# A change to a kernel

A Trainium2 kernel in Tile. Each change is traced through the code before it is run; then its result is given, and at the end why.

## The reference

~~~python
import math
import jax, jax.numpy as jnp
from jax import lax
import numpy as np
D_MODEL = 1024
BATCH = 1
SEQ = 2048
DEPTH = 1
GRID_W = 64
ROPE_THETA = 10000.0
Q_BLOCK = 128
EPS = 1e-6
MLA_HEADS = 8
Q_LORA = 384
KV_LORA = 256
MLA_NOPE = 64
MLA_ROPE = 32
MLA_V = 64
MLA_QK = MLA_NOPE + MLA_ROPE
GQA_HEADS = 8
GQA_KV_HEADS = 2
GQA_HD = 64
IN_SPLITS = (Q_LORA, KV_LORA, MLA_ROPE, GQA_HEADS * GQA_HD, GQA_KV_HEADS * GQA_HD, GQA_KV_HEADS * GQA_HD)
IN_WIDTH = sum(IN_SPLITS)
MLA_OUT = MLA_HEADS * MLA_V
GQA_OUT = GQA_HEADS * GQA_HD
MIX_WIDTH = MLA_OUT + GQA_OUT
D_FF = int(math.ceil((8 * D_MODEL / 3) / 256) * 256)
kernel_name = "hybrid_mla_gqa_axial_encoder_block"
def rmsnorm(x, g):
    xf = x.astype(jnp.float32)
    y = xf * lax.rsqrt(jnp.mean(xf * xf, axis=-1, keepdims=True) + EPS)
    return (y * g.astype(jnp.float32)).astype(x.dtype)
def axial_angles(rows, d_rot):
    d_ax = d_rot // 2
    inv = ROPE_THETA ** (-(jnp.arange(0, d_ax, 2, dtype=jnp.float32) / d_ax))
    row = jnp.repeat(jnp.arange(rows, dtype=jnp.float32), GRID_W)
    col = jnp.tile(jnp.arange(GRID_W, dtype=jnp.float32), rows)
    return row[:, None] * inv[None, :], col[:, None] * inv[None, :]
def rotate(x, ang):
    n = x.shape[-1] // 2
    c = jnp.cos(ang)[:, None, :].astype(x.dtype)
    s = jnp.sin(ang)[:, None, :].astype(x.dtype)
    x1, x2 = x[..., :n], x[..., n:]
    return jnp.concatenate([x1 * c - x2 * s, x1 * s + x2 * c], axis=-1)
def axial_rope(x, ang_r, ang_c):
    d_ax = x.shape[-1] // 2
    return jnp.concatenate([rotate(x[..., :d_ax], ang_r), rotate(x[..., d_ax:], ang_c)], axis=-1)
def blocked_attention(q, k, v, scale):
    B, S, H, D = q.shape
    Hk = k.shape[2]
    G = H // Hk
    Dv = v.shape[-1]
    nb = S // Q_BLOCK
    kf = k.astype(jnp.float32)
    vf = v.astype(jnp.float32)
    qb = q.reshape(B, nb, Q_BLOCK, Hk, G, D).transpose(1, 0, 3, 4, 2, 5)
    def one_block(qblk):
        s = jnp.einsum('bkgqd,bskd->bkgqs', qblk.astype(jnp.float32), kf) * scale
        p = jax.nn.softmax(s, axis=-1)
        return jnp.einsum('bkgqs,bskd->bkgqd', p, vf)
    o = lax.map(one_block, qb)
    o = o.transpose(1, 0, 4, 2, 3, 5).reshape(B, S, H * Dv)
    return o.astype(q.dtype)
def setup_inputs(seed: int = 0) -> dict:
    key = jax.random.key(seed)
    ks = jax.random.split(key, 20)
    L = DEPTH
    def w(k, shape, fan_in):
        return jax.random.normal(k, shape, jnp.float32) * (fan_in ** -0.5)
    def gain(k, n):
        return 1.0 + 0.02 * jax.random.normal(k, (L, n), jnp.float32)
    return {
        "x": jax.random.normal(ks[0], (BATCH, SEQ, D_MODEL), jnp.float32),
        "norm1_g": gain(ks[1], D_MODEL),
        "w_in": w(ks[2], (L, D_MODEL, IN_WIDTH), D_MODEL),
        "q_a_norm_g": gain(ks[3], Q_LORA),
        "w_q_b": w(ks[4], (L, Q_LORA, MLA_HEADS * MLA_QK), Q_LORA),
        "kv_a_norm_g": gain(ks[5], KV_LORA),
        "w_kv_b": w(ks[6], (L, KV_LORA, MLA_HEADS * (MLA_NOPE + MLA_V)), KV_LORA),
        "mla_q_norm_g": gain(ks[7], MLA_QK),
        "mla_k_norm_g": gain(ks[8], MLA_QK),
        "gqa_q_norm_g": gain(ks[9], GQA_HD),
        "gqa_k_norm_g": gain(ks[10], GQA_HD),
        "mla_out_norm_g": gain(ks[11], MLA_OUT),
        "gqa_out_norm_g": gain(ks[12], GQA_OUT),
        "w_o": w(ks[13], (L, MIX_WIDTH, D_MODEL), MIX_WIDTH),
        "norm2_g": gain(ks[14], D_MODEL),
        "w_gate": w(ks[15], (L, D_MODEL, D_FF), D_MODEL),
        "w_up": w(ks[16], (L, D_MODEL, D_FF), D_MODEL),
        "w_down": w(ks[17], (L, D_FF, D_MODEL), D_FF),
    }
def reference(x, norm1_g, w_in, q_a_norm_g, w_q_b, kv_a_norm_g, w_kv_b,
              mla_q_norm_g, mla_k_norm_g, gqa_q_norm_g, gqa_k_norm_g,
              mla_out_norm_g, gqa_out_norm_g, w_o, norm2_g, w_gate, w_up, w_down):
    B, S, _ = x.shape
    rows = S // GRID_W
    ang_r_mla, ang_c_mla = axial_angles(rows, MLA_ROPE)
    ang_r_gqa, ang_c_gqa = axial_angles(rows, GQA_HD)
    offsets = list(np.cumsum(IN_SPLITS)[:-1])
    for l in range(DEPTH):
        h = rmsnorm(x, norm1_g[l])
        p = h @ w_in[l]
        cq, ckv, kpe, gq, gk, gv = jnp.split(p, offsets, axis=-1)
        cq = rmsnorm(cq, q_a_norm_g[l])
        q_a = (cq @ w_q_b[l]).reshape(B, S, MLA_HEADS, MLA_QK)
        ckv = rmsnorm(ckv, kv_a_norm_g[l])
        kv = (ckv @ w_kv_b[l]).reshape(B, S, MLA_HEADS, MLA_NOPE + MLA_V)
        k_nope, v_a = kv[..., :MLA_NOPE], kv[..., MLA_NOPE:]
        k_pe = jnp.broadcast_to(kpe[:, :, None, :], (B, S, MLA_HEADS, MLA_ROPE))
        k_a = jnp.concatenate([k_nope, k_pe], axis=-1)
        q_a = rmsnorm(q_a, mla_q_norm_g[l])
        k_a = rmsnorm(k_a, mla_k_norm_g[l])
        q_a = jnp.concatenate([q_a[..., :MLA_NOPE], axial_rope(q_a[..., MLA_NOPE:], ang_r_mla, ang_c_mla)], axis=-1)
        k_a = jnp.concatenate([k_a[..., :MLA_NOPE], axial_rope(k_a[..., MLA_NOPE:], ang_r_mla, ang_c_mla)], axis=-1)
        o_a = blocked_attention(q_a, k_a, v_a, MLA_QK ** -0.5)
        q_b = rmsnorm(gq.reshape(B, S, GQA_HEADS, GQA_HD), gqa_q_norm_g[l])
        k_b = rmsnorm(gk.reshape(B, S, GQA_KV_HEADS, GQA_HD), gqa_k_norm_g[l])
        v_b = gv.reshape(B, S, GQA_KV_HEADS, GQA_HD)
        q_b = axial_rope(q_b, ang_r_gqa, ang_c_gqa)
        k_b = axial_rope(k_b, ang_r_gqa, ang_c_gqa)
        o_b = blocked_attention(q_b, k_b, v_b, GQA_HD ** -0.5)
        mixed = jnp.concatenate([rmsnorm(o_a, mla_out_norm_g[l]), rmsnorm(o_b, gqa_out_norm_g[l])], axis=-1)
        x = x + mixed @ w_o[l]
        h2 = rmsnorm(x, norm2_g[l])
        x = x + (jax.nn.silu(h2 @ w_gate[l]) * (h2 @ w_up[l])) @ w_down[l]
    return x
_drawn_inputs = setup_inputs
def setup_inputs(seed=0):
    import zlib
    import numpy as np
    out = dict(_drawn_inputs(seed))
    spreads = {}
    factors = {'q_a_norm_g': 5.767,
     'kv_a_norm_g': 2.945,
     'mla_q_norm_g': 5.577,
     'mla_k_norm_g': 4.836,
     'gqa_q_norm_g': 4.744,
     'gqa_k_norm_g': 4.756,
     'mla_out_norm_g': 5.149,
     'gqa_out_norm_g': 5.424,
     'norm2_g': 5.124}
    for name, (base, spread) in spreads.items():
        noise = np.random.default_rng([zlib.crc32(name.encode()), seed]).standard_normal(out[name].shape)
        drawn = base * np.exp(spread * noise) if base else spread * noise
        out[name] = __import__('jax').numpy.asarray(drawn.astype(out[name].dtype))
    for name, factor in factors.items():
        out[name] = (out[name] * factor).astype(out[name].dtype)
    return out
~~~

## The kernel

This version passes the check below. Parts that the changes do not touch are left out, as marked.

~~~python
import math
from contextlib import ExitStack
import numpy as np
import concourse.bass as bass
import concourse.tile as tile
from concourse import mybir
from concourse.masks import make_identity
from concourse._compat import with_exitstack
F32 = mybir.dt.float32
F32R = mybir.dt.float32r
BF16 = mybir.dt.bfloat16
AF = mybir.ActivationFunctionType
ALU = mybir.AluOpType
AX = mybir.AxisListType
PSUM = bass.MemoryType.PSUM
DRAM = bass.MemoryType.DRAM
P = 128
S = 2048
NT = S // P
D = 1024
KD = D // P
QL, KVL, ROPE, NOPE, QK, VD = 384, 256, 32, 64, 96, 64
H = 8
HD = 64
GKV = 2
FF = 2816
NF = FF // P
NP = NF // 2
EPS = 1e-6
GRID_W = 64
TAB = 2 * HD + 2 * ROPE
VW = 130
CH = 512
NCH = S // CH
def _bc(ap, axis, shape):
    return ap.unsqueeze(axis).to_broadcast(shape)
# ... lines 37 to 44 left out
):
# ... lines 46 to 50 left out
    dram = ctx.enter_context(tc.tile_pool(name="dram", bufs=1, space=DRAM))
    const = ctx.enter_context(tc.tile_pool(name="const", bufs=1))
    d_qh = dram.tile([H, QK, S], F32, name="d_qh")
    d_ql = dram.tile([H, QK, S], F32, name="d_ql")
    d_kh = dram.tile([H, QK, S], F32, name="d_kh")
    d_kl = dram.tile([H, QK, S], F32, name="d_kl")
    d_gqh = dram.tile([H, HD, S], F32, name="d_gqh")
    d_gql = dram.tile([H, HD, S], F32, name="d_gql")
    d_gkh = dram.tile([GKV, HD, S], F32, name="d_gkh")
    d_gkl = dram.tile([GKV, HD, S], F32, name="d_gkl")
    d_v = dram.tile([H + GKV, P, NT, VW], F32, name="d_v")
    d_one = dram.tile([1, S], F32, name="d_one")
    d_x1 = dram.tile([NT, P, D], F32, name="d_x1")
    d_h = dram.tile([NCH, P, KD, CH], F32, name="d_h")
    d_s = dram.tile([2, 7, P, KD // 2, CH], F32, name="d_s")
    d_a = dram.tile([2, 7, NP, P, CH], F32, name="d_a")
    d_w = dram.tile([7, NP, P, CH], F32, name="d_w")
    ident = const.tile([P, P], F32, name="ident")
# ... lines 69 to 71 left out
    BANKS = {"sc": 4, "mx": 2, "px": 1, "py": 1}
    TURN = ["sc", "mx", "px", "sc", "sc", "mx", "sc", "py"]
    turn = [0]
    def pst(tag=None):
        uid[0] += 1
        if "a" in pools:
            return pools["a"].tile([P, CH], F32, tag="pa", name=f"pa_{uid[0]}")
        if tag is None:
            tag = TURN[turn[0] % len(TURN)]
            turn[0] += 1
        return pools["b"].tile([P, CH], F32, tag=tag, name=f"{tag}_{uid[0]}", bufs=BANKS[tag])
    def store(dst, src):
        nc.sync.dma_start(dst, src.bitcast(F32))
    def fetch(dst, src):
        nc.sync.dma_start(dst.bitcast(F32), src)
    NG = 23
    C_QA, C_KVA, C_MO, C_GO, C_N2, C_Q, C_K, C_IN = 0, 3, 5, 9, 13, 21, 22, 23
    grow1 = const.tile([KD, P], F32, name="grow1")
    grow = const.tile([NG, P], F32, name="grow")
    gcol = const.tile([P, NG + KD], F32, name="gcol")
    grq = const.tile([P, ROPE], F32, name="grq")
    grk = const.tile([P, ROPE], F32, name="grk")
    ggq = const.tile([P, HD], F32, name="ggq")
    ggk = const.tile([P, HD], F32, name="ggk")
# ... lines 96 to 99 left out
    def load_gains():
        for g, c, n in ((q_a_norm_g, C_QA, 3), (kv_a_norm_g, C_KVA, 2), (mla_out_norm_g, C_MO, 4),
                        (gqa_out_norm_g, C_GO, 4), (norm2_g, C_N2, 8)):
            nc.sync.dma_start(grow[c:c + n, :], g.rearrange("o (k p) -> (o k) p", p=P))
        nc.sync.dma_start(grow[C_Q:C_Q + 1, 0:NOPE], mla_q_norm_g[:, 0:NOPE])
        nc.sync.dma_start(grow[C_K:C_K + 1, 0:NOPE], mla_k_norm_g[:, 0:NOPE])
        nc.sync.dma_start(grq, mla_q_norm_g[0, NOPE:QK].partition_broadcast(P))
        nc.sync.dma_start(grk, mla_k_norm_g[0, NOPE:QK].partition_broadcast(P))
    small = ctx.enter_context(tc.tile_pool(name="small", bufs=4))
    def rstd(dst, src, n):
        uid[0] += 1
        m = src.shape[-1]
        v = small.tile([P, 16], F32, tag="rv", name=f"rv_{uid[0]}")[:, 0:m]
        t = small.tile([P, 16], F32, tag="rt", name=f"rt_{uid[0]}")[:, 0:m]
        nc.vector.tensor_scalar(out=v, in0=src, scalar1=1.0 / n, scalar2=EPS,
                                op0=ALU.mult, op1=ALU.add)
        nc.scalar.activation(out=t, in_=v, func=AF.Sqrt)
        nc.vector.reciprocal(dst, t)
        nc.vector.tensor_tensor(out=v, in0=v, in1=dst, op=ALU.mult)
        nc.vector.scalar_tensor_tensor(out=t, in0=v, scalar=-0.5, in1=dst, op0=ALU.mult, op1=ALU.mult)
        nc.vector.scalar_tensor_tensor(out=dst, in0=t, scalar=1.5, in1=dst, op0=ALU.add, op1=ALU.mult)
    def split_w(hi, lo, raw, col):
        nc.scalar.activation(out=hi, in_=raw, func=AF.Copy, scale=gcol[:, col:col + 1])
        nc.vector.scalar_tensor_tensor(out=lo, in0=raw, scalar=gcol[:, col:col + 1], in1=hi,
                                       op0=ALU.mult, op1=ALU.subtract)
    def mm3(dst, ah, al, bh, bl, first, last):
        nc.tensor.matmul(dst, ah, bh, start=first, stop=False)
        nc.tensor.matmul(dst, ah, bl, start=False, stop=False)
        nc.tensor.matmul(dst, al, bh, start=False, stop=last)
    def transpose_split(hi, lo, src, n):
        for b0 in range(0, n, 4):
            m = min(4, n - b0)
            tp = pst()
            for j in range(m):
                nc.tensor.transpose(tp[:, j * P:(j + 1) * P], src[:, (b0 + j) * P:(b0 + j + 1) * P], ident)
            hv = hi[:, b0:b0 + m, :].rearrange("p a b -> p (a b)")
            lv = lo[:, b0:b0 + m, :].rearrange("p a b -> p (a b)")
            nc.scalar.copy(hv, tp[:, 0:m * P])
            nc.vector.tensor_tensor(out=lv, in0=tp[:, 0:m * P], in1=hv, op=ALU.subtract)
    a_in, a_rest, a_ps = ExitStack(), ExitStack(), ExitStack()
    awi = a_in.enter_context(tc.tile_pool(name="awi", bufs=1))
    aw = a_rest.enter_context(tc.tile_pool(name="aw", bufs=1, side="right"))
    a1 = a_rest.enter_context(tc.tile_pool(name="a1", bufs=1, side="right"))
    a2 = a_rest.enter_context(tc.tile_pool(name="a2", bufs=2, side="right"))
    pools["a"] = a_ps.enter_context(tc.tile_pool(name="pa", bufs=8, space=PSUM))
    def gain_cols(src, c, n):
        gps = pst()
        nc.tensor.transpose(gps[:, 0:n], src, ident[:n, :n])
        nc.vector.tensor_copy(gcol[:, c:c + n], gps[:, 0:n])
    WIN = 1440
    wih = [awi.tile([P, WIN], F32R, name=f"wih{k}") for k in range(KD)]
    wil = [awi.tile([P, WIN], F32R, name=f"wil{k}") for k in range(KD)]
    wqh = [aw.tile([P, H * QK], F32R, name=f"wqh{k}") for k in range(3)]
    wql = [aw.tile([P, H * QK], F32R, name=f"wql{k}") for k in range(3)]
    wkh = [aw.tile([P, H * P], F32R, name=f"wkh{k}") for k in range(2)]
    wkl = [aw.tile([P, H * P], F32R, name=f"wkl{k}") for k in range(2)]
    slots = (("stg", a2), ("qst0", a1), ("stg", a2), ("qst1", a1), ("kst0", a1), ("kst1", a1))
    slot = [0]
    def load_w(w, k, cuts, hi, lo, col):
        for c0, c1 in cuts:
            tag, pool = slots[slot[0] % len(slots)]
            slot[0] += 1
            raw = pool.tile([P, c1 - c0], F32, tag=tag, name=f"raw_{col}_{k}_{c0}")
            nc.sync.dma_start(raw, w[k * P:(k + 1) * P, c0:c1])
            split_w(hi[:, c0:c1], lo[:, c0:c1], raw, col)
    st = {}
    def a_load(t):
        d = st[t] = {}
        d["x"] = xt = a2.tile([P, D], F32, tag="x", name=f"x_{t}")
        nc.sync.dma_start(xt, x[t * P:(t + 1) * P, :])
    def a_tab(t):
        d = st[t]
        d["tab"] = tab = a2.tile([P, TAB], F32, tag="tab", name=f"tab_{t}")
        nc.sync.dma_start(tab, rope_tab[t * P:(t + 1) * P, :])
    def a_t1(t):
        d = st[t]
        d["ss"] = ss = a2.tile([P, 4], F32, tag="ss", name=f"ss_{t}", bufs=3)
        junk = a1.tile([P, D], F32, tag="junk", name=f"jx_{t}")
        nc.scalar.activation(out=junk, in_=d["x"], func=AF.Square, accum_out=ss[:, 0:1])
        d["xh"] = a1.tile([P, KD, P], F32R, tag="xh", name=f"xh_{t}")
        d["xl"] = a1.tile([P, KD, P], F32R, tag="xl", name=f"xl_{t}")
        transpose_split(d["xh"], d["xl"], d["x"], KD)
    P_GQA = (("pg", 672, 512), ("pv", 1184, 256))
    P_MLA = (("pc", 0, 384), ("pk", 384, 288))
    def a_p(t, chunks):
        d = st[t]
        ss = d["ss"]
        for nm, c0, n in chunks:
# ... lines 188 to 191 left out
            if nm == "pc":
                d["craw"] = craw = a2.tile([P, 672], F32, tag="craw", name=f"craw_{t}")
                nc.vector.tensor_copy(craw[:, 0:384], pt[:, 0:384])
                junk = a1.tile([P, D], F32, tag="junk", name=f"jc_{t}")
                nc.scalar.activation(out=junk[:, 0:QL], in_=pt[:, 0:QL], func=AF.Square,
                                     accum_out=ss[:, 1:2])
            elif nm == "pk":
                nc.vector.tensor_copy(craw[:, 384:672], pt[:, 0:288])
                junk = a1.tile([P, D], F32, tag="junk", name=f"jk_{t}")
# ... lines 201 to 204 left out
    def a_scal1(t):
        d = st[t]
        d["r"] = r = a2.tile([P, 8], F32, tag="r", name=f"r_{t}", bufs=3)
# ... lines 208 to 210 left out
        for nm, g in (("tq", ggq), ("tk", ggk)):
            d[nm] = tg = a2.tile([P, 2 * HD], F32, tag=nm, name=f"{nm}_{t}")
# ... lines 213 to 218 left out
    def a_scal2(t):
        d = st[t]
        ss, r = d["ss"], d["r"]
        nc.vector.tensor_scalar(out=r[:, 2:5], in0=ss[:, 1:4], scalar1=r[:, 1:2], scalar2=None,
                                op0=ALU.mult)
        rstd(r[:, 5:6], r[:, 2:3], QL)
        rstd(r[:, 6:7], r[:, 3:4], KVL)
        nc.vector.tensor_scalar(out=r[:, 5:7], in0=r[:, 5:7], scalar1=r[:, 0:1], scalar2=None,
                                op0=ALU.mult)
        d["r2"] = r2 = a2.tile([P, 2], F32, tag="r2", name=f"r2_{t}", bufs=3)
        nc.vector.tensor_tensor(out=r2, in0=r[:, 5:7], in1=r[:, 5:7], op=ALU.mult)
    def rope(dst, src, cc, sn, nh, dim, nm, eng=None):
        eng = eng or nc.gpsimd
        t1 = a1.tile([P, H, HD], F32, tag="t1", name=f"t1_{nm}")
        t2 = a1.tile([P, H, HD], F32, tag="t2", name=f"t2_{nm}")
# ... lines 234 to 243 left out
    def head_sums(dst, src, nh, dim, nm):
        junk = a1.tile([P, D], F32, tag="junk", name=f"jh_{nm}")
        jv = junk[:, 0:nh * dim].rearrange("p (h d) -> p h d", d=dim)
        nc.scalar.activation(out=jv, in_=src, func=AF.Square)
        nc.vector.tensor_reduce(out=dst, in_=jv, axis=AX.X, op=ALU.add)
    def a_gqa(t, eng=None):
        d = st[t]
        r = d["r"]
        d["gqo"] = gqo = a1.tile([P, H, HD], F32, tag="gqo", name=f"gqo_{t}")
        d["gko"] = gko = a1.tile([P, GKV, HD], F32, tag="gko", name=f"gko_{t}")
        hs = a2.tile([P, H + GKV], F32, tag="hs", name=f"hs_{t}")
# ... lines 255 to 265 left out
        d["vst"] = vst = a2.tile([P, H + GKV, VW], F32R, tag="stg", name=f"vst_{t}")
# ... lines 267 to 273 left out
    def a_t3(t):
        d = st[t]
        d["ch"] = a1.tile([P, 5, P], F32R, tag="ch", name=f"ch_{t}")
        d["cl"] = a1.tile([P, 5, P], F32R, tag="cl", name=f"cl_{t}")
        transpose_split(d["ch"], d["cl"], d["craw"], 5)
    def a_qkv(t):
# ... lines 280 to 282 left out
        d["qo"] = qo = a1.tile([P, H, QK], F32, tag="qo", name=f"qo_{t}")
        d["ko"] = ko = a1.tile([P, H, QK], F32, tag="ko", name=f"ko_{t}")
        hs = a2.tile([P, 2, H], F32, tag="hm", name=f"hm_{t}")
        rn = a2.tile([P, 2, H], F32, tag="rn", name=f"rn_{t}")
        kp = a2.tile([P, 1, ROPE], F32, tag="kp", name=f"kp_{t}")
# ... lines 288 to 336 left out
    def a_t4m(t, which="qk"):
        d = st.pop(t) if which[-1] == "k" else st[t]
        tok = slice(t * P, (t + 1) * P)
        for nm, src, col, dh, dl in (("q", d["qo"], C_Q, d_qh, d_ql), ("k", d["ko"], C_K, d_kh, d_kl)):
            if nm not in which:
                continue
            hi = a1.tile([QK, H, P], F32R, tag=f"{nm}st0", name=f"{nm}sh_{t}")
            lo = a1.tile([QK, H, P], F32R, tag=f"{nm}st1", name=f"{nm}sl_{t}")
# ... lines 345 to 356 left out
    def a_t4g(t):
        d = st[t]
        tok = slice(t * P, (t + 1) * P)
        hi = a1.tile([P, 5, P], F32R, tag="gst0", name=f"gsh_{t}")
        lo = a1.tile([P, 5, P], F32R, tag="gst1", name=f"gsl_{t}")
# ... lines 362 to 388 left out
    one = a1.tile([1, D], F32, tag="junk", name="one")
# ... lines 390 to 422 left out
    op = c_stack.enter_context(tc.tile_pool(name="op", reuse_waits="tile", bufs=2))
    bs = b_stack.enter_context(tc.tile_pool(name="bs", reuse_waits="tile", bufs=2))
    UN = NT // 2
    QHB, QLB = 3, 2
    EXB, PHB, PLB = 3, 5, 6
    AHEAD = 24
    EARLY = 12
    HEADAT = 12
    GQA = dict(
        S=-1.6, E=-0.05, C=0.6, B=1.2, Cq=0.85, Bp=1.9, A=1.4, M=1.7, R=0.65, Sh=1.6, Sc=1.9, px=5.45,
        py=7.45, X=0.6, Y=0.75, Z=0.7, T=3.6, D=1.49,
# ... lines 434 to 436 left out
    MLA = dict(
        S=-1.75, E=-0.05, C=0.7, B=1.4, Cq=0.8, Bp=1.4, A=1.35, M=-4.1, R=0.5, Sh=1.6, Sc=1.2, px=5.9,
        py=7.35, X=1.0, Y=1.1, Z=0.75, T=3.85, D=2.1,
# ... lines 440 to 442 left out
    ORDER = list(range(H, 2 * H)) + list(range(H))
    CHUNKS = len(ORDER) * NCH
    TOTAL = CHUNKS * NT
    WOAT = (TOTAL - 60, TOTAL - 40, TOTAL + 2, TOTAL + 4)
    heads, shared, late, late_v = {}, {}, [], []
    def load_head(n):
# ... lines 449 to 451 left out
        if h < H:
            hd["kh"] = kh = op.tile([QK + 1, S], F32R, tag="op0", name=f"kh_{h}")
            hd["kl"] = kl = op.tile([QK, S], F32R, tag="op1", name=f"kl_{h}")
# ... lines 455 to 457 left out
        else:
# ... lines 459 to 463 left out
            else:
                hd["kk"] = kk = op.tile([P, S], F32R, tag="op0", name=f"kk_{h}")
                hd["k1"] = k1 = op.tile([HD + 1, S], F32R, tag="op1", name=f"k1_{h}")
# ... lines 467 to 477 left out
        if one is not None:
            fetch(one, d_one)
            hd["v"] = v = op.tile([P, NT, VW], F32R, tag="opv", name=f"v_{h}")
# ... lines 481 to 487 left out
    def load_q(u, lo):
# ... lines 489 to 491 left out
        if lo:
            ql = bs.tile([QK, CH], F32R, tag="ql", name=f"ql_{u}", bufs=QLB)
# ... lines 494 to 498 left out
        else:
            qh = bs.tile([P, CH], F32R, tag="qh", name=f"qh_{u}", bufs=QHB)
# ... lines 501 to 508 left out
    def mla(u):
        return heads_mla[u // NCH]
    heads_mla = [h < H for h in ORDER]
    def pace(u):
        return MLA if mla(u) else GQA
    def row_sum(i):
        return i % UN in pace(i // UN)["sums"]
    def block(m):
        u, r = divmod(m, NT)
        return (u, r % 4, r // 4) if u == 0 else (u, r // 4, r % 4)
    def max_mm(m):
        u, qt, kc = block(m)
        hd = heads[u // NCH]
        if m % NT == 0:
            cms[u] = (bs.tile([P, 4, 4], F32, tag="cm", name=f"cm_{u}"),
                      bs.tile([P, 4], F32, tag="cx", name=f"cx_{u}"))
# ... lines 525 to 532 left out
    def max_reduce(m):
        u, qt, kc = block(m)
        cm, cx = cms[u]
        nc.vector.tensor_reduce(out=cm[:, qt, kc:kc + 1], in_=pms.pop(m), axis=AX.X, op=ALU.max)
        if kc == 3:
            nc.vector.tensor_reduce(out=cx[:, qt:qt + 1], in_=cm[:, qt, :], axis=AX.X, op=ALU.max)
    def shift_mm(u):
        pcs[u] = pc = pst("mx")
        nc.tensor.transpose(pc[0:4, 0:P], cms.pop(u)[1], ident)
    def shift_row(u):
        cr = bs.tile([4, P], F32R, tag="cr", name=f"cr_{u}")
        nc.scalar.activation(out=cr, in_=pcs.pop(u)[0:4, 0:P], func=AF.Copy, scale=-1.0)
        dst = qs[u, 0][QK:QK + 1, :] if mla(u) else qs[u, 1][HD:HD + 1, :]
        nc.scalar.dma_start(dst.bitcast(F32).rearrange("o (a b) -> o a b", a=4), cr.bitcast(F32))
# ... lines 547 to 559 left out
    def expo(g):
        i, e = divmod(g, 2)
        out = scs[g]
        if row_sum(i):
            if e == 0:
                exs[i] = bw.tile([P, 2, CH], F32, tag="ex", name=f"ex_{i}", bufs=EXB)
            out = exs[i][:, e]
        nc.scalar.activation(out=out, in_=scs.pop(g) if row_sum(i) else out, func=AF.Exp,
                             scale=(QK if mla(g // NT) else HD) ** -0.5)
    def part(tiles, tag, i, bufs):
        if i not in tiles:
            tiles[i] = bw.tile([P, 2, CH], F32R, tag=tag, name=f"{tag}_{i}", bufs=bufs)
        return tiles[i]
    def high(g):
        i, e = divmod(g, 2)
        nc.scalar.copy(part(phs, "ph", i, PHB)[:, e], scs[g])
    def low(g):
        i, e = divmod(g, 2)
        nc.vector.tensor_tensor(out=part(pls, "pl", i, PLB)[:, e], in0=scs.pop(g), in1=phs[i][:, e],
                                op=ALU.subtract)
    def high_unit(i):
        nc.scalar.copy(part(phs, "ph", i, PHB), exs[i])
    def low_unit(i):
        nc.gpsimd.tensor_tensor(out=part(pls, "pl", i, PLB), in0=exs.pop(i), in1=phs[i], op=ALU.subtract)
    def add(i):
# ... lines 585 to 591 left out
        else:
            acc = bw.tile([P, 2, CH], F32, tag="acc", name=f"acc_{u}")
# ... lines 594 to 598 left out
    def pv_high(g):
        u, kt = divmod(g, NT)
        if kt == 0:
            pxs[u] = pst("px")
        v = heads[u // NCH]["v"]
        nc.tensor.matmul(pxs[u], v[:, kt, 0:P], phs[g // 2][:, g % 2], start=kt == 0, stop=kt == NT - 1)
    def pv_low(g):
        u, kt = divmod(g, NT)
        i, e = divmod(g, 2)
        if kt == 0:
            pys[u] = pst("py")
        v, py = heads[u // NCH]["v"], pys[u][0:VD + 1, :]
        if row_sum(i):
            nc.tensor.matmul(py, tail1, phs[i][:, e], start=False, stop=False)
        nc.tensor.matmul(py, v[:, kt, VD:P + 1], pls[i][:, e], start=kt == 0, stop=kt == NT - 1)
        if e == 1:
            phs.pop(i)
            pls.pop(i)
    def out_copy(u):
        nc.scalar.copy(xs_[u % 2][0:VD, :], pxs[u][VD:P, :])
    def out_x(u):
        xs = xs_[u % 2]
        nc.vector.tensor_tensor(out=xs[0:VD, :], in0=pxs.pop(u)[0:VD, :], in1=xs[0:VD, :], op=ALU.add)
    def out_y(u):
        o65s[u] = o65 = bw.tile([VD + 1, CH], F32, tag="o65", name=f"o65_{u}")
        nc.vector.tensor_tensor(out=o65, in0=pys.pop(u)[0:VD + 1, :], in1=xs_[u % 2], op=ALU.add)
    def out_mm(u):
        o65 = o65s.pop(u)
        acc = accs.pop(u)[0]
        pts[u] = pt = pst("mx")
        pv = pt.rearrange("p (a b) -> p a b", b=P)
        for j in range(4):
            js = slice(j * P, (j + 1) * P)
            nc.tensor.transpose(pv[:, j, 0:VD + 1], o65[:, js], ident[0:VD + 1, 0:VD + 1])
            nc.tensor.matmul(pv[:, j, VD + 2:VD + 3], acc[:, 0, js], ones, start=True, stop=True)
    def out_div(u):
        n, c = divmod(u, NCH)
        col = heads[n]["col"]
        pv = pts.pop(u).rearrange("p (a b) -> p a b", b=P)
        rd = bw.tile([P, 4, 1], F32, tag="rd", name=f"rd_{u}")
        nc.vector.tensor_copy(rd, pv[:, :, VD + 2:VD + 3])
        nc.vector.tensor_tensor(out=rd, in0=pv[:, :, VD:VD + 1], in1=rd, op=ALU.add)
        nc.vector.reciprocal(rd, rd)
        nc.vector.tensor_tensor(out=o_sb[c][:, :, col:col + VD], in0=pv[:, :, 0:VD],
                                in1=rd.to_broadcast([P, 4, VD]), op=ALU.mult)
    wo = []
    raws = {}
    def load_wo(k):
        raws[k] = raw = (bw if k < 4 else cw).tile([P, D], F32, tag="ex" if k < 4 else "raw", name=f"wr_{k}",
                                                   bufs=EXB if k < 4 else 3)
        nc.sync.dma_start(raw, w_o[k * P:(k + 1) * P, :])
    def split_wo(k):
        wt = (op if k < 4 else gp).tile([P, 2, D], F32R, tag=f"op{k % 2}", name=f"wo_{k}")
        wo.append(wt)
        split_w(wt[:, 0], wt[:, 1], raws.pop(k), C_MO + k)
    cst = {}
    def c_mix(t):
        d = cst[t] = {}
        ms = op.tile([P, 2, KD, P], F32R, tag="opv", name=f"ms_{t}")
        d["mh"], d["ml"] = ms[:, 0], ms[:, 1]
        transpose_split(d["mh"], d["ml"], o_sb[t // 4][:, t % 4, :], KD)
# ... lines 660 to 676 left out
    pools["b"] = ctx.enter_context(tc.tile_pool(name="pb", reuse_waits="tile", bufs=1, space=PSUM))
    a_t4m(t)
    a_rest.close()
    os_ = ctx.enter_context(tc.tile_pool(name="os", reuse_waits="tile", bufs=4, side="right"))
    o_sb = [os_.tile([P, 4, D], F32, tag="o", name=f"o_{c}") for c in range(NCH)]
    b0 = b_stack.enter_context(tc.tile_pool(name="b0", reuse_waits="tile", bufs=1))
    bw = b_stack.enter_context(tc.tile_pool(name="bw", reuse_waits="tile", bufs=2))
    ones = b0.tile([P, 1], F32, name="ones")
    nc.gpsimd.memset(ones, 1.0)
    tail1 = b0.tile([P, VD + 1], F32R, name="tail1")
    nc.gpsimd.memset(tail1[:, 0:VD].bitcast(F32), 0.0)
    nc.gpsimd.memset(tail1[:, VD:VD + 1].bitcast(F32), 1.0)
    xs_ = [b0.tile([VD + 1, CH], F32, name=f"xs{i}") for i in range(2)]
# ... lines 690 to 692 left out
    def at(key, fn, *args):
        key = max(key, latest.get(fn, key))
        latest[fn] = key
        ops.append((key, len(ops), fn, args))
        return key
# ... lines 698 to 711 left out
        ky = at(g + q["py"] + q["dy"][kt], pv_low, g)
        if kt == NT - 1:
            at(kx + q["X"], out_copy, u)
            k = at(kx + q["Y"], out_x, u)
            k = at(max(k + 0.01, ky + q["Z"]), out_y, u)
            k = at(k + q["T"], out_mm, u)
            at(k + q["D"], out_div, u)
    for m in range(EARLY, TOTAL):
        u = m // NT
        q = pace(u)
        k = m - AHEAD + q["M"]
        at(k, max_mm, m)
        k = at(k + q["R"], max_reduce, m)
        if m % NT == NT - 1:
            k = at(k + q["Sh"], shift_mm, u)
            at(k + q["Sc"], shift_row, u)
    for n in range(1, len(ORDER)):
        at((n - 1) * NCH * NT + HEADAT if n > 1 else -99, load_head, n)
    for u in range(CHUNKS):
        if u >= QHB - 1:
            at(NT * (u - QHB + 1) + 1.2, load_q, u, 0)
        if u >= QLB - 1:
            at(NT * (u - QLB + 1) + 1.2, load_q, u, 1)
    for k in range(4):
        at(WOAT[k], load_wo, k)
        at(WOAT[k] + 8, split_wo, k)
    ops.sort(key=lambda o: (round(o[0], 4), o[1]))
    engines = mybir.EngineType
    with tc.manual_schedule(engines={engines.PE, engines.Activation, engines.DVE, engines.Pool}):
        for _, _, fn, args in ops:
            fn(*args)
    c_mix(0)
    b_stack.close()
    gp = c_stack.enter_context(tc.tile_pool(name="gp", reuse_waits="tile", bufs=2))
    SEVEN = {
        1: (((0, 1), (3, 1)), ((0, 1), (3, 1)), ((0, 1), (3, 1))),
        2: (((2, 1), (3, 1)), ((0, 1),), ((2, 1), (3, -1))),
        3: (((0, 1),), ((1, 1), (3, -1)), ((1, 1), (3, 1))),
        4: (((3, 1),), ((2, 1), (0, -1)), ((0, 1), (2, 1))),
        5: (((0, 1), (1, 1)), ((3, 1),), ((0, -1), (1, 1))),
        6: (((2, 1), (0, -1)), ((0, 1), (1, 1)), ((3, 1),)),
        7: (((1, 1), (3, -1)), ((2, 1), (3, 1)), ((0, 1),)),
    }
    HK = KD // 2
    ORDER7 = (2, 5, 3, 4, 1, 6, 7)
    SUMS = [i for i in ORDER7 if len(SEVEN[i][1]) == 2]
    def block_sum(eng, out, terms, get):
        eng.tensor_tensor(out=out, in0=get(terms[0][0]), in1=get(terms[1][0]),
                          op=ALU.add if terms[1][1] > 0 else ALU.subtract)
    def split(hi, lo, src):
        nc.scalar.copy(hi, src)
        nc.vector.tensor_tensor(out=lo, in0=src, in1=hi, op=ALU.subtract)
    hraw = {}
    def load_h(T):
        for kh in range(2):
            hraw[T, kh] = hr = os_.tile([P, HK, 2, CH], F32, tag="o", name=f"hr_{T}_{kh}")
            for th in range(2):
                nc.sync.dma_start(hr[:, :, th, :], d_h[2 * T + th, :, kh * HK:(kh + 1) * HK, :])
    def token_sum(T, i, q):
        acc = fw.tile([P, CH], F32, tag="ss", name=f"ss_{T}_{i}_{q}")
        block_sum(nc.gpsimd, acc, SEVEN[i][1], lambda blk: hraw[T, blk // 2][:, q, blk % 2, :])
        nc.sync.dma_start(d_s[T, i - 1, :, q, :], acc)
    fw = ctx.enter_context(tc.tile_pool(name="fw", reuse_waits="tile", bufs=2, side="right"))
    cw = c_stack.enter_context(tc.tile_pool(name="cw", reuse_waits="tile", bufs=2))
    for k in range(4, KD):
        load_wo(k)
        split_wo(k)
    with tc.tile_pool(name="c1", reuse_waits="tile", bufs=1) as c1:
        gn2 = c1.tile([P, D], F32, name="gn2")
        nc.sync.dma_start(gn2, norm2_g[0].partition_broadcast(P))
        def c_stat(t):
            d = cst[t]
            o = o_sb[t // 4][:, t % 4, :]
            d["ss"] = ss = c1.tile([P, 4], F32, tag="css", name=f"css_{t}", bufs=4)
            junk = c1.tile([P, CH], F32, tag="cj", name=f"cj_{t}")
            for g in range(2):
                nc.scalar.activation(out=junk, in_=o[:, g * CH:(g + 1) * CH], func=AF.Square,
                                     accum_out=ss[:, g:g + 1])
            rstd(ss[:, 0:2], ss[:, 0:2], CH)
            d["x1"] = c1.tile([P, D], F32, tag="x1", name=f"x1_{t}", bufs=2)
            nc.sync.dma_start(d["x1"], x[t * P:(t + 1) * P, :])
        def c_proj(t):
            d = cst[t]
            x1, ss = d["x1"], d["ss"]
            for g in range(2):
                for n in range(2):
                    cs = slice(n * CH, (n + 1) * CH)
                    pt = pst()
                    for k in range(4 * g, 4 * g + 4):
                        mm3(pt, d["mh"][:, k, :], d["ml"][:, k, :], wo[k][:, 0, cs], wo[k][:, 1, cs],
                            k == 4 * g, k == 4 * g + 3)
                    nc.vector.scalar_tensor_tensor(out=x1[:, cs], in0=pt, scalar=ss[:, g:g + 1], in1=x1[:, cs],
                                                   op0=ALU.mult, op1=ALU.add)
            nc.sync.dma_start(d_x1[t], x1)
            h2 = o_sb[t // 4][:, t % 4, :]
            nc.scalar.activation(out=h2, in_=x1, func=AF.Square, accum_out=ss[:, 2:3])
            rstd(ss[:, 3:4], ss[:, 2:3], D)
            nc.vector.scalar_tensor_tensor(out=h2, in0=x1, scalar=ss[:, 3:4], in1=gn2,
                                           op0=ALU.mult, op1=ALU.mult)
            d["h2"] = h2
        def c_h2(t):
            d = cst.pop(t)
            hs = fw.tile([P, KD, P], F32, tag="hs", name=f"hs_{t}", bufs=1)
            for b0 in (0, 4):
                tp = pst()
                for j in range(4):
                    nc.tensor.transpose(tp[:, j * P:(j + 1) * P], d["h2"][:, (b0 + j) * P:(b0 + j + 1) * P], ident)
                nc.scalar.copy(hs[:, b0:b0 + 4, :].rearrange("p a b -> p (a b)"), tp)
            b, o = divmod(t * P, CH)
            nc.sync.dma_start(d_h[b, :, :, o:o + P], hs)
        c_stat(0)
        for t in range(NT):
            if t + 1 < NT:
                c_mix(t + 1)
                c_stat(t + 1)
            c_proj(t)
            if t > 0:
                c_h2(t - 1)
            if t == NT // 2:
                load_h(0)
            elif t > NT // 2 and t - NT // 2 - 1 < len(SUMS):
                for q in range(HK):
                    token_sum(0, SUMS[t - NT // 2 - 1], q)
    c_stack.close()
    cp = ctx.enter_context(tc.tile_pool(name="cp", reuse_waits="tile", bufs=12, side="right"))
    with tc.tile_pool(name="gu", reuse_waits="tile", bufs=1) as gu:
        bop, raws, cs = {}, {}, {}
        def tokens_operand(T, i):
            if T == 0:
                if i in ORDER7[5:]:
                    b = os_.tile([P, 2, HK, CH], F32R, tag="o", name=f"b{i}")
                    bop[i] = b[:, 0], b[:, 1]
                else:
                    bop[i] = tuple(gu.tile([P, HK, CH], F32R, name=f"b{i}{e}") for e in "hl")
            hi, lo = bop[i]
            st_ = os_.tile([P, HK, CH], F32, tag="o", name=f"hs_{T}_{i}")
            if i in SUMS:
                nc.sync.dma_start(st_, d_s[T, i - 1])
            else:
                kh, th = divmod(SEVEN[i][1][0][0], 2)
                nc.sync.dma_start(st_, d_h[2 * T + th, :, kh * HK:(kh + 1) * HK, :])
            for q in range(HK):
                split(hi[:, q, :], lo[:, q, :], st_[:, q, :])
        def load_gu(j, nm, T):
            w = w_gate if nm == "g" else w_up
            raws[nm] = raw = fw.tile([P, 2, KD, P], F32, tag="raw", name=f"r{nm}_{T}_{j}")
            for fh in range(2):
                f = j + fh * NP
                nc.sync.dma_start(raw[:, fh], w[:, f * P:(f + 1) * P].rearrange("(k p) c -> p k c", p=P))
        def product(T, j, nm, i):
            raw, terms = raws[nm], SEVEN[i][0]
            def block(blk):
                return raw[:, blk // 2, (blk % 2) * HK:(blk % 2 + 1) * HK, :]
            ah = fw.tile([P, HK, P], F32R, tag="ah", name=f"ah_{nm}{T}_{j}_{i}", bufs=5)
            al = fw.tile([P, HK, P], F32R, tag="al", name=f"al_{nm}{T}_{j}_{i}", bufs=5)
            src = block(terms[0][0])
            if len(terms) == 2:
                src = fw.tile([P, HK, P], F32, tag="as", name=f"as_{nm}{T}_{j}_{i}")
                block_sum(nc.gpsimd if nm == "g" else nc.vector, src, terms, block)
            split(ah, al, src)
            bh, bl = bop[i]
            pt = pst()
            for q in range(HK):
                mm3(pt, ah[:, q, :], al[:, q, :], bh[:, q, :], bl[:, q, :], q == 0, q == HK - 1)
            for blk, sign in SEVEN[i][2]:
                c = cs.get((nm, blk))
                if c is None:
                    cs[nm, blk] = c = cp.tile([P, CH], F32, tag="c", name=f"c{nm}_{T}_{j}_{blk}")
                    nc.scalar.activation(out=c, in_=pt, func=AF.Copy, scale=float(sign))
                else:
                    nc.vector.tensor_tensor(out=c, in0=c, in1=pt, op=ALU.add if sign > 0 else ALU.subtract)
        def finish(T, j):
            act = {}
            for blk in (1, 2, 3, 0):
                g, u = cs.pop(("g", blk)), cs.pop(("u", blk))
                nc.scalar.activation(out=g, in_=g, func=AF.Silu)
                nc.vector.tensor_tensor(out=u, in0=u, in1=g, op=ALU.mult)
                act[(0, 2, 1, 3)[blk]] = u
            for i in (5, 2, 6, 7, 1, 3, 4):
                terms = SEVEN[i][0]
                acc = act[terms[0][0]]
                if len(terms) == 2:
                    acc = cp.tile([P, CH], F32, tag="c", name=f"ga_{T}_{j}_{i}")
                    block_sum(nc.vector, acc, terms, lambda blk: act[blk])
                nc.sync.dma_start(d_a[T, i - 1, j], acc)
        wvs = {}
        def load_wv(k):
            wvs[k] = wv = os_.tile([P, 4, CH], F32, tag="o", name=f"wv_{k}")
            for fh in range(2):
                f = k + fh * NP
                nc.sync.dma_start(wv[:, 2 * fh:2 * fh + 2, :].rearrange("p a b -> p (a b)"), w_down[f * P:(f + 1) * P, :])
        def down_sum(k, i):
            acc = fw.tile([P, CH], F32, tag="ss", name=f"ws_{k}_{i}")
            block_sum(nc.gpsimd, acc, SEVEN[i][1], lambda blk: wvs[k][:, blk, :])
            nc.sync.dma_start(d_w[i - 1, k], acc)
        aside = [(load_h, 1)] + [(token_sum, 1, i, q) for i in SUMS for q in range(HK)] + [(load_wv, 0)]
        for k in range(NP):
            if k + 1 < NP:
                aside.append((load_wv, k + 1))
            aside += [(down_sum, k, i) for i in SUMS]
        for T in range(2):
            for j in range(NP):
                first, last = j == 0, j == NP - 1
                for nm in "gu":
                    load_gu(j, nm, T)
                if first or last:
                    for i in ORDER7:
                        if first and T == 0:
                            tokens_operand(0, i)
                        for nm in "gu":
                            product(T, j, nm, i)
                        if last and T == 0:
                            tokens_operand(1, i)
                        if first and T == 0 and i == ORDER7[0]:
                            c_h2(NT - 1)
                else:
                    for nm in "gu":
                        for i in ORDER7:
                            product(T, j, nm, i)
                            if aside:
                                fn, *args = aside.pop(0)
                                fn(*args)
                if T == 0 or not last:
                    finish(T, j)
    with tc.tile_pool(name="dg", reuse_waits="tile", bufs=6) as dg:
        steps = [(T, i, k) for T in range(2) for i in ORDER7 for k in range(NP)]
        raws = {}
        def load_step(n):
            T, i, k = steps[n]
            raws[n] = rw, rt = [dg.tile([P, CH], F32, tag=f"raw{e}", name=f"r{e}_{T}_{i}_{k}") for e in "wt"]
            if i in SUMS:
                nc.sync.dma_start(rw, d_w[i - 1, k])
            else:
                fh, dh = divmod(SEVEN[i][1][0][0], 2)
                f = k + fh * NP
                nc.sync.dma_start(rw, w_down[f * P:(f + 1) * P, dh * CH:(dh + 1) * CH])
            nc.sync.dma_start(rt, d_a[T, i - 1, k])
        AHEAD_D = 5
        for n in range(AHEAD_D):
            load_step(n)
        finish(1, NP - 1)
        for T in range(2):
            xc = [os_.tile([P, 4, D], F32, tag="o", name=f"xc_{T}_{th}") for th in range(2)]
            for th in range(2):
                for j in range(4):
                    nc.sync.dma_start(xc[th][:, j, :], d_x1[8 * T + 4 * th + j])
            left = {blk: sum(blk == b for i in ORDER7 for b, _ in SEVEN[i][2]) for blk in range(4)}
            for i in ORDER7:
                acc = [pst() for _ in range(4)]
                for k in range(NP):
                    n = steps.index((T, i, k))
                    if n + AHEAD_D < len(steps):
                        load_step(n + AHEAD_D)
                    parts = []
                    for e, raw in zip("wt", raws.pop(n)):
                        hi = dg.tile([P, CH], F32R, tag=f"{e}h", name=f"{e}h_{T}_{i}_{k}")
                        lo = dg.tile([P, CH], F32R, tag=f"{e}l", name=f"{e}l_{T}_{i}_{k}")
                        split(hi, lo, raw)
                        parts += [hi, lo]
                    bh, bl, ah, al = parts
                    for j in range(4):
                        js = slice(j * P, (j + 1) * P)
                        mm3(acc[j], ah[:, js], al[:, js], bh, bl, k == 0, k == NP - 1)
                for blk, sign in SEVEN[i][2]:
                    th, dh = divmod(blk, 2)
                    left[blk] -= 1
                    for j in range(4):
                        cv = xc[th][:, j, dh * CH:(dh + 1) * CH]
                        nc.vector.tensor_tensor(out=cv, in0=cv, in1=acc[j], op=ALU.add if sign > 0 else ALU.subtract)
                        if left[blk] == 0:
                            t = 8 * T + 4 * th + j
                            nc.sync.dma_start(out[t * P:(t + 1) * P, dh * CH:(dh + 1) * CH], cv)
def _rope_table():
    def angles(d_rot):
        d_ax = d_rot // 2
        inv = np.float32(10000.0) ** (-(np.arange(0, d_ax, 2, dtype=np.float32) / np.float32(d_ax)))
        rows = S // GRID_W
        row = np.repeat(np.arange(rows, dtype=np.float32), GRID_W)
        col = np.tile(np.arange(GRID_W, dtype=np.float32), rows)
        return [row[:, None] * inv[None, :], col[:, None] * inv[None, :]]
    parts = []
    for d_rot in (HD, ROPE):
        c, s = [], []
        for ang in angles(d_rot):
            c += [np.cos(ang), np.cos(ang)]
            s += [-np.sin(ang), np.sin(ang)]
        parts += c + s
    return np.ascontiguousarray(np.concatenate(parts, axis=1).astype(np.float32))
_INS = ["x", "norm1_g", "w_in", "q_a_norm_g", "w_q_b", "kv_a_norm_g", "w_kv_b",
        "mla_q_norm_g", "mla_k_norm_g", "gqa_q_norm_g", "gqa_k_norm_g",
        "mla_out_norm_g", "gqa_out_norm_g", "w_o", "norm2_g", "w_gate", "w_up", "w_down"]
_OUTS = [((1, S, D), "float32")]
def kernel(**inputs):
    import concourse.bacc as _bacc
    from concourse.bass_utils import run_bass_kernel_spmd as _run
    nc = _bacc.Bacc("TRN2", target_bir_lowering=False, num_devices=1, dynamic_dma_scratch_size=1024)
    arrays, args = {}, []
    feeds = [(n, np.ascontiguousarray(inputs[n])) for n in _INS] + [("rope_tab", _rope_table())]
    for name, a in feeds:
        arrays[f"in_{name}_dram"] = a
        args.append(nc.dram_tensor(f"in_{name}_dram", a.shape, mybir.dt.from_np(a.dtype), kind="ExternalInput").ap())
    for i, (shape, dtype) in enumerate(_OUTS):
        dt = mybir.dt.from_np(np.dtype(dtype))
        args.append(nc.dram_tensor(f"out_{i}_dram", shape, dt, kind="ExternalOutput").ap())
    with tile.TileContext(nc) as tc:
        hybrid_block_kernel(tc, *args)
    r = _run(nc, [arrays], core_ids=[0])
    return r.results[0]["out_0_dram"]
~~~

## The check

Each version is built for the chip and then run in the instruction-level simulator with its race detector on. The run must end, and the outputs must be finite and agree with the reference within bounds. A version can fail by a data race, a semaphore race, a deadlock, NaN or inf, wrong values, a read of memory that it has not written, or a refusal by the build. The simulator fills memory that was never written with NaN and refuses most reads of bytes that still belong to an earlier tile. Tile gives a tile its slot at its first write; tiles of one tag take their slots in the order in which the code first writes them, while other ready work may be reordered; a deadlock over slots is found when the kernel is built.

## Change 1, to the kernel above

~~~diff
--- before.py
+++ after.py
@@ -909,6 +909,7 @@
             if k + 1 < NP:
                 aside.append((load_wv, k + 1))
             aside += [(down_sum, k, i) for i in SUMS]
+        nth = 0
         for T in range(2):
             for j in range(NP):
                 first, last = j == 0, j == NP - 1
@@ -928,7 +929,8 @@
                     for nm in "gu":
                         for i in ORDER7:
                             product(T, j, nm, i)
-                            if aside:
+                            nth += 1
+                            if aside and nth % 2 == 0:
                                 fn, *args = aside.pop(0)
                                 fn(*args)
                 if T == 0 or not last:
~~~

### Trace

1. Hunks.
- Hunk 1 adds the counter `nth = 0` before `for T in range(2)`. It touches no buffer.
- Hunk 2 adds `nth += 1` after each middle-trip `product` and pops `aside` only when `nth % 2 == 0`. It moves `load_h(1)`, `token_sum(1, ...)`, `load_wv` and `down_sum`, so it touches tag "o" of `os_`, tag "ss" of `fw`, `hraw`, `wvs`, `d_s[1]` and `d_w`.

2. Length of `aside`. `SEVEN[i][1]` has two terms for i = 1, 3, 4, 6, 7 and one term for i = 2, 5. `SUMS` is therefore [3, 4, 1, 6, 7], and `HK` = 4, `NP` = 22 // 2 = 11.
- `load_h`: 1 item, position 1.
- `token_sum`: 5 × 4 = 20 items, positions 2 to 21.
- `load_wv(0)`: position 22.
- k = 0..9: one load and five sums each, 60 items. k = 10: five sums.
- The total is 22 + 60 + 5 = 87.

3. Number of pops. The `else` branch runs for j = 1..9, with 2 × 7 = 14 products per trip, so 126 per T. The old code had 126 pops in T = 0 and emptied the list there. The new code has 7 pops per trip, 63 per T and 126 in all. Can items be left unrun? No: 126 ≥ 87. The last 24 items run in T = 1, and item 87 runs at `nth` = 174, which is product 48 of T = 1, in j = 4.

4. Trips by hand.
- T = 0, j = 1: `nth` 1..14, items 1 to 7.
- j = 3: items 15 to 21, the last token sums.
- j = 4: items 22 to 28, `load_wv(0)`, `load_wv(1)` and the five sums of k = 0.
- Block k holds positions 23 + 6k to 28 + 6k. Block 5 is 53 to 58 and block 6 is 59 to 64.
- j = 9: items 57 to 63, ending with `load_wv(7)` at 59 and four sums of k = 6 at 60 to 63. Item 64, `down_sum(6, 7)`, waits for T = 1, j = 1.

5. Is `d_s[1]` written before it is read? The writer is `dma_start(d_s[T, i - 1, :, q, :], acc)`, done by j = 3. The reader is `dma_start(st_, d_s[T, i - 1])` in `tokens_operand(1, i)` at T = 0, j = 10. The write is traced seven trips earlier, and `d_s` is a pool tile, so Tile has the writer on record and orders the read after it.

6. Is `d_w` written in time? It is read only in `load_step`, inside the `dg` pool, after both T loops. The final `down_sum(10, 7)` is traced at T = 1, j = 4, ahead of the first `load_step(0)`. All 55 slices exist by then.

7. Slots of tag "o". `os_` has `bufs=4`. In `tokens_operand(0, i)`, `if i in ORDER7[5:]` allocates `b6` and `b7` from tag "o". Every `product(T, j, nm, 6)` and `product(T, j, nm, 7)` reads them, and `tokens_operand(1, i)` rewrites them in place, so both are held until T = 1, j = 10. Two slots remain for everything else. Early on, the two `hraw[1, kh]` tiles use them and are last read by item 21, before `load_wv(0)` at item 22.

8. Tag "o" at T = 0, j = 10. At this point `wv_6` is written (item 53) and still has the reader at item 64. `wv_7` is written (item 59) and its readers are items 66 to 70. With `b6` and `b7` that makes four live tiles in four slots. In the old order all `wv` tiles were finished at item 87, in j = 7, so two slots were free here.

Now `if last and T == 0: tokens_operand(1, i)` runs `st_ = os_.tile([P, HK, CH], F32, tag="o", ...)` for i = 2. This is a fifth tile of the tag, and its first write follows that of `wv_7` in code order.

9. Can a slot be freed for `hs_1_2`?
- `b6` and `b7`: their release needs the T = 1 products, which read `bop[i]` rewritten from the `st_` tiles. That depends on the blocked tile.
- `wv_6` and `wv_7`: their remaining `down_sum` calls do not depend on `bop` through data. They run on GpSimd and write tag "ss" of `fw`, which only `token_sum` and `down_sum` use.

10. Can those calls be moved ahead? This section is outside `tc.manual_schedule`, so ready work may be reordered. Item 64 needs `wv_6`, already loaded, and an "ss" slot (`bufs=2`). The previous "ss" tiles, items 62 and 63, are released after their stores to `d_w`. Item 64 is the next first write of "ss" in code order, so it is ready and can be scheduled while `hs_1_2` waits. That releases `wv_6`.

11. After that release. The order of first writes on "o" is `hs_1_2`, `hs_1_5`, and on to `hs_1_7`, then `wv_8`. `hs_1_2` takes the freed slot, and its `split` needs only the products of i = 2 traced before it. Items 66 to 70 read only `wv_7` and follow item 64 on "ss", so they can also move ahead and free a second slot. The seven `st_` tiles rotate, `wv_8` follows, and the five-tile count of step 8 closes no cycle. The "ss" stores on `nc.sync` are placed by the same scheduler, ahead of the waiting load.

12. Values and space. No operand, shape or pool size changes, and `wvs[k]` is set before its sums in list order.

13. Weighing. No unwritten read or wrong value was found. The riskiest access is the write of `st_` for `hs_1_2` with tag "o" full. It is closed by `acc = fw.tile([P, CH], F32, tag="ss", ...)` in `down_sum`, whose tag order does not pass through any blocked tile. A build-time deadlock remains the main risk if item 64 is not moved ahead. The forecast is a pass.

Verdict before the run: it passes the check (chance of passing: 66 in 100).

### Result

The version passed the check. It also gave the right result on a Trainium2 chip.

## Why change 1 passed

A near version produced NaN or inf:

~~~text
NonfiniteError: d_w_74 has 65536 nan elements, 100%
~~~

From that version to this one:

~~~diff
--- before.py
+++ after.py
@@ -910,4 +910,5 @@
                 aside.append((load_wv, k + 1))
             aside += [(down_sum, k, i) for i in SUMS]
+        nth = 0
         for T in range(2):
             for j in range(NP):
@@ -929,6 +930,6 @@
                         for i in ORDER7:
                             product(T, j, nm, i)
-                            turn[0] += 1
-                            if aside and turn[0] % 3 == 0:
+                            nth += 1
+                            if aside and nth % 2 == 0:
                                 fn, *args = aside.pop(0)
                                 fn(*args)
~~~

The risk is how fast `aside` drains. The code sets the rule: every item must be popped before `load_step` reads `d_w`. The list holds 1 + 20 + 1 + 10 × 6 + 5 = 87 items. The `else` branch runs 2 × 9 × 14 = 252 products, so `nth % 2 == 0` offers 126 pops. The token sums end at item 21 (T = 0, j = 3), before `tokens_operand(1, i)` reads `d_s`.

The near version popped on `turn[0] % 3 == 0`. Each `product` also advances `turn` through `pst()`, so the counter moves by 2 per product. 2 is coprime to 3, so each 126-product stretch gives 42 pops: 84 in all. Items 85 to 87, `down_sum(10, i)` for i = 1, 6, 7, never ran. The message reports 65536 = 128 × 512 NaN elements in `d_w`, one slice. It is likely `d_w[0, 10]`, the first missing slice in `ORDER7`. On a chip (not run), stale DRAM would reach the output.

The second place is tag "o", full at T = 0, j = 10. It holds because the build may reorder ready work, and `down_sum(6, 7)` waits on no blocked tile.

The trace in hindsight. The forecast was right. Step 3 decided it: 126 pops against 87 items, the margin the near version lacked with 84. Steps 5 and 6 closed the `d_s` and `d_w` reads. Steps 10 and 11 rested on the stated reordering rule and assumed that Tile would move items 64 and 66 to 70 ahead. The kernel built and ran, which settles the slot deadlock on tag "o" that step 13 left as the main risk. No step rested on left-out lines.

To carry over. When a change thins out how often a list of deferred work is popped, count the pops against the list length, including anything else that advances the counter (here `pst()` advances `turn`). Then check that each deferred write is traced before its first reader, and that the delayed tiles still fit the `bufs` of their tag.
